# Two hybrid layers: gated delta, HGRN, latent attention, modulated norms and feed-forward

A Trainium2 kernel in Tile, and a series of changes to it. Each change is traced through the code, then its result is given.

The kernel runs two layers over 640 tokens of width 1024, held as two halves of 320 columns. Weights for `gemm` are streamed by `weights`, split into an F32R high and low part, and multiplied on TensorE in three accumulating passes; ScalarE and VectorE evacuate PSUM and do the elementwise work. Large blocks come from the `region` pool, whose tags `h`, `r`, `w0` and `w1` have 8, 12, 7 and 7 slots, and PSUM tiles come in tags of two banks each. `run` calls `setup`, loads and normalises the halves, calls `start`, then calls `layer` twice. Dependences between tile accesses, in the order of the code, give semaphore waits.

## The inputs

The reference program's inputs, by name, type and shape:

~~~text
x_prompt: float32 [1, 128, 1024]
x_sample: float32 [1, 512, 1024]
cache_mla_ckv: float32 [1, 2, 128, 256]
cache_mla_krope: float32 [1, 2, 128, 64]
state_gdn: float32 [1, 2, 2, 4, 64, 64]
state_hgrn: float32 [1, 2, 2, 4, 64, 64]
c: float32 [1, 1024]
c_ctx: float32 [1024]
w_ada: float32 [2, 1024, 6144]
b_ada: float32 [2, 6144]
g_pre_mix: float32 [2, 1024]
g_post_mix: float32 [2, 1024]
g_pre_ffn: float32 [2, 1024]
g_post_ffn: float32 [2, 1024]
w_in: float32 [2, 1024, 3024]
w_out: float32 [2, 1024, 1024]
gdn_conv_w: float32 [2, 768, 5]
gdn_a_log: float32 [2, 2, 4]
gdn_dt_bias: float32 [2, 2, 4]
gdn_norm_w: float32 [2, 64]
hgrn_lb: float32 [2, 256]
hgrn_norm_w: float32 [2, 64]
mla_q_norm_w: float32 [2, 384]
mla_w_uq: float32 [2, 384, 768]
mla_kv_norm_w: float32 [2, 256]
mla_w_ukv: float32 [2, 256, 1024]
w_ffn_in: float32 [2, 1024, 5632]
w_ffn_out: float32 [2, 2816, 1024]
~~~

## The kernel

This version passes the check below. Parts that the changes do not touch are left out, as marked.

~~~python
import math
from contextlib import ExitStack
import numpy as np
import concourse.bass as bass
import concourse.tile as tile
from concourse import mybir
F32 = mybir.dt.float32
F32R = mybir.dt.float32r
U32 = mybir.dt.uint32
AF = mybir.ActivationFunctionType
ALU = mybir.AluOpType
AX = mybir.AxisListType
L = 2
D = 1024
KD = 8
TS, TP, TC = 512, 128, 128
NT = TS + TP
HALF = NT // 2
NC = NT // 64
NCS = TS // 64
NFF = 22
EPS = 1e-6
FLOOR = 1e-30
HALVES = ((0, HALF), (HALF, NT), (HALF, TS), (TS, NT))
SEGS = (((0, HALF, 0),), ((HALF, TS, 0), (TS, NT, 1)), ((HALF, TS, 0),), ((TS, NT, 1),))
BASE = (0, HALF, HALF, HALF)
WHOLE = tuple(enumerate(HALVES[:2]))
def local(piece):
    a, b = HALVES[piece]
    return slice(a - BASE[piece], b - BASE[piece])
QSCALE = 192 ** -0.5
HP = (slice(0, 64), slice(64, 128))
BUFS = {"h": 8, "r": 12, "w0": 7, "w1": 7}
NRAW = 3
WK = 4
WPRI = 20000
ORDER = "g0 g1 i0|2*e0 i1+L0|2*m0+e1 P0|f0 a0|m1+f1"
ALAG, BLAG = 3, 1
NSP, NFILL, NPACE = 6, 8, 8
AD0, AD1 = 7, 7
SPRI = 5000
NKEEP = 6
GR = (1, 2), (1, 2)
MPRI = 8000
HPRI = 0
KPRI = 0
CPRI = 8000
T_Q, T_K, T_V, T_Z = 0, 1, 2, 3
W_AB = 8
FIRST = ((W_AB, ("g0", "g1")), (T_Z, ("g0", "g1")))
W_HG = 9
W_CQ = 19
W_CKV = 22
N_WIN = 24
V_GPM, V_GOM, V_GPF, V_GOF, V_BADA = 0, 8, 16, 24, 32
V_CONV, V_GNW, V_HNW, V_QNW, V_KNW = 80, 110, 111, 112, 115
V_ALOG, V_DT = 117, 121
NVEC = 125
C_ID, C_OBD, C_L, C_U, C_GM, C_LU = 0, 128, 256, 512, 640, 1024
C_SEL, C_PERM, C_DUP = 1152, 1168, 1296
NCST = 1552
def shape_constants():
# ... lines 63 to 66 left out
    c[:, C_ID:C_ID + 128] = np.eye(128)
    c[:, C_OBD:C_OBD + 128] = same
    c[:, C_L:C_L + 128] = same & (t[:, None] > t[None, :])
    c[:, C_L + 128:C_L + 256] = same & (t[:, None] < t[None, :])
    i = np.arange(64)
    c[:, C_U:C_U + 64] = t[:, None] <= i[None, :]
    c[:, C_U + 64:C_U + 128] = t[:, None] >= i[None, :]
    r, q = t[:, None], i[None, :]
    c[:, C_GM:C_GM + 64] = r == q
    for n, b in enumerate((2, 4, 8, 16, 32)):
        blk = (r // (2 * b)) == (q // (2 * b))
        lo = blk & ((r // b) % 2 == 1) & ((q // b) % 2 == 0)
# ... lines 79 to 95 left out
def rope_tables():
    rows = TS // 64
    row = np.repeat(np.arange(rows, dtype=np.float32), 64)
    col = np.tile(np.arange(64, dtype=np.float32), rows)
# ... lines 100 to 110 left out
def gview(arr, g):
    return arr[:, g, 0:NCS] if g < 2 else arr[:, :, NCS:NC]
def pview(t, g):
    if g < 2:
        return t.rearrange("p (c t) -> p c t", t=64)
    return t[:, 0:256].rearrange("p (d c t) -> p d c t", d=2, t=64)
def flat3(ap):
    return ap.rearrange("p c t -> p (c t)")
def all_mask(m):
    return m.unsqueeze(2).to_broadcast([128, 2, NC, 64])
def all_scal(s):
    return s.unsqueeze(3).to_broadcast([128, 2, NC, 64])
def units(g):
    if g < 2:
        return [(g, c, c * 64) for c in range(NCS)]
    return [(d, NCS + c, (d * 2 + c) * 64) for d in range(2) for c in range(NC - NCS)]
def two(ap, i0, i1):
    st = i1 - i0
    if st > 0:
        return ap[:, i0:i1 + 1:st]
    return ap[:, i0:(i1 - 1 if i1 > 0 else None):st]
class Builder:
    def __init__(self, ctx, tc, I, O, dbg=None):
        self.tc, self.nc, self.I, self.O = tc, tc.nc, I, O
        self.dbg = dbg
        mk = lambda n, **k: ctx.enter_context(tc.tile_pool(name=n, bufs=1, **k))
        self.cp = mk("const")
        self.rp = mk("region")
        self.wp = mk("weights")
        self.sp = mk("small")
        self.pp = mk("psum", space=bass.MemoryType.PSUM)
        self.dp = mk("dram", space=bass.MemoryType.DRAM)
# ... lines 143 to 145 left out
    def nm(self, s):
        self.uid += 1
        return f"{s}_{self.uid}"
    def blk(self, shape, dt=F32, tag=None):
        tag = tag or self.btag
        return self.rp.tile(list(shape), dt, tag=tag, name=self.nm(tag), bufs=BUFS[tag])
    def use(self, ptag, btag):
        self.ptag, self.btag = ptag, btag
    def small(self, tag, shape, bufs=1, dt=F32):
        return self.sp.tile(shape, dt, tag=tag, name=self.nm(tag), bufs=bufs)
    def ps(self, shape=(128, 512), tag=None):
        tag = tag or self.ptag
        if tag == "g":
            self.alt = 1 - getattr(self, "alt", 0)
            tag = f"g{self.alt}"
        return self.pp.tile(list(shape), F32, tag=tag, name=self.nm("m"), bufs=2)
    def tap(self, name, ap):
        if self.dbg is not None:
            self.dbg(self.nc, name, ap)
    def setup(self):
        nc, I = self.nc, self.I
        nc.scalar.preload_act_table_set("natural_log_exp_and_others")
        ct = self.small("ct", [128, KD, 2])
        nc.sync.dma_start(out=ct, in_=I["cT"])
        self.cst = self.cp.tile([128, NCST], F32, name="cst")
        nc.sync.dma_start(out=self.cst[:, 0:C_OBD], in_=I["cst"][:, 0:C_OBD])
        self.vec = self.cp.tile([128, L, NVEC], F32, name="vec")
        nc.sync.dma_start(out=self.vec, in_=I["vecs"])
        c = self.cst
        self.ident = c[:, C_ID:C_ID + 128]
        self.obd = c[:, C_OBD:C_OBD + 128]
        self.Lm = c[:, C_L:C_L + 256].rearrange("p (d j) -> p d j", d=2)
        self.U = c[:, C_U:C_U + 128].rearrange("p (d j) -> p d j", d=2)
        self.GM = c[:, C_GM:C_GM + 384].rearrange("p (b j) -> p b j", b=6)
        self.lo16, self.up16 = c[:, C_LU:C_LU + 64], c[:, C_LU + 64:C_LU + 128]
        self.sel = c[:, C_SEL:C_SEL + 16].rearrange("p (h j) -> p h j", h=2)
        self.perm = c[:, C_PERM:C_PERM + 128]
        self.dup = c[:, C_DUP:C_DUP + 256].rearrange("p (r j) -> p r j", r=2)
        self.onesD = self.cp.tile([128, 128], F32, name="onesD")
        nc.vector.memset(self.onesD, 1.0 / D)
        self.epst = self.cp.tile([128, 1], F32, name="epst")
        nc.vector.memset(self.epst, EPS)
        self.onet = self.cp.tile([128, 1], F32, name="onet")
        nc.vector.memset(self.onet, 1.0)
        self.drP = [self.dp.tile([8, 2 * NC, 16, 16], F32, name=f"drP{i}") for i in range(2)]
        self.drT = [self.dp.tile([8, 2 * NC, 16, 16], F32, name=f"drT{i}") for i in range(2)]
        self.xd = [self.dp.tile([128, KD, NT], F32, name=f"xd{i}") for i in range(3)]
        self.mods, self.mod = {}, {}
        e = self.small("ce", [128, KD, 2])
        nc.scalar.activation(e, ct, AF.Exp, scale=-1.0)
        nc.vector.tensor_scalar_add(e, e, 1.0)
        nc.vector.reciprocal(e, e)
        self.sc = self.cp.tile([128, KD, 32], F32, name="silu_c")
        nc.vector.memset(self.sc, 0.0)
        nc.vector.tensor_tensor(out=self.sc[:, :, 0:2], in0=ct, in1=e, op=ALU.mult)
        lb = self.small("lbe", [128, L, 2])
        nc.sync.dma_start(out=lb, in_=I["lb"])
        mxl = self.small("lbm", [128, 2])
        nc.vector.tensor_tensor(out=mxl, in0=lb[:, 0], in1=lb[:, 1], op=ALU.max)
        for l in range(L):
            nc.vector.tensor_tensor(out=lb[:, l], in0=lb[:, l], in1=mxl, op=ALU.subtract)
        nc.scalar.activation(lb, lb, AF.Exp)
        sm = self.small("lbs", [128, 2])
        nc.vector.tensor_tensor(out=sm, in0=lb[:, 0], in1=lb[:, 1], op=ALU.add)
        nc.vector.reciprocal(sm, sm)
        self.lb = self.cp.tile([128, L, 2], F32, name="lbounds")
        self.lb1 = self.cp.tile([128, L, 2], F32, name="lbounds1")
        g = self.small("lbg", [128, L, 2])
        for l in range(L):
            nc.vector.tensor_tensor(out=g[:, l], in0=lb[:, l], in1=sm, op=ALU.mult)
# ... lines 216 to 219 left out
    def ada(self, l, groups, tag, btag, depth):
# ... lines 221 to 223 left out
        if l not in self.mods:
            self.mods[l] = self.small("mods", [128, 48, 2], bufs=2)
        mods = self.mods[l]
        for ng in groups:
# ... lines 228 to 238 left out
            unit += 1
            nc.scalar.activation(row, acc, AF.Copy)
            tp = self.ps(tag=tag)
            for b in range(4):
# ... lines 243 to 250 left out
    def start(self, xs, tag, btag, depth):
# ... lines 252 to 257 left out
        for f in range(2):
            acc = self.ps((64, 512), tag)
            for k in range(KD):
                for q in range(2):
                    raw = ring[unit // 2 % depth][:, unit % 2]
                    unit += 1
                    nc.sync.dma_start(out=raw, in_=I["w_ada"][0, 0, k, f + 2 * q])
                    nc.tensor.matmul(acc[32 * q:32 * q + 32, :], lhsT=self.sc[:, k, :], rhs=raw,
                                     start=(k == 0), stop=(k == KD - 1), tile_position=(0, 32 * q))
            row = self.small("row", [64, 512], bufs=1)
            nc.scalar.activation(row, acc, AF.Copy)
            tp = self.ps((128, 4, 2, 32), tag)
            for b in range(4):
                nc.tensor.transpose(tp[:, b].rearrange("p q r -> p (q r)"), row[:, b * 128:(b + 1) * 128], self.ident[0:64, 0:64])
            md = self.small("md", [128, 2, 4, 2], bufs=2)
            for q in range(2):
                nc.vector.tensor_tensor(out=md[:, q], in0=tp[:, :, q, 0:2],
                                        in1=bada[:, q, f].unsqueeze(2).to_broadcast([128, 4, 2]), op=ALU.add)
            G = self.small("mg", [128, 4, 2], bufs=2)
            nc.vector.tensor_scalar_add(G, md[:, 1], 1.0)
            nc.vector.tensor_tensor(out=G, in0=G, in1=gpm[:, f].unsqueeze(2).to_broadcast([128, 4, 2]), op=ALU.mult)
            for s in range(2):
                self.modulate(xs[s], h[s], G, md[:, 0], s, f * 4)
        nc.sync.dma_start(out=self.cst[:, C_OBD:], in_=I["cst"][:, C_OBD:])
        return h
    def ada_end(self, l, ng):
        nc = self.nc
        mods = self.mods[l]
        def gv(off):
            return self.vec[:, l, off:off + 8].unsqueeze(2).to_broadcast([128, 8, 2])
        def gain(nme, sc, off):
            t = self.small(nme, [128, 8, 2], bufs=2)
            nc.vector.tensor_scalar_add(t, sc, 1.0)
            nc.vector.tensor_tensor(out=t, in0=t, in1=gv(off), op=ALU.mult)
            return t
        def gate(nme, gt, off):
            t = self.small(nme, [128, 8, 2], bufs=2)
            nc.vector.tensor_tensor(out=t, in0=gt, in1=gv(off), op=ALU.mult)
            return t
        m = self.mod.setdefault(l, {})
        if ng == 0:
            m["sh1"] = mods[:, 0:8]
            m["G1"] = gain("G1", mods[:, 8:16], V_GPM)
        if ng == 1:
            m["sh2"] = mods[:, 24:32]
            m["P1"] = gate("P1", mods[:, 16:24], V_GOM)
        if ng == 2:
            m["G2"] = gain("G2", mods[:, 32:40], V_GPF)
            m["P2"] = gate("P2", mods[:, 40:48], V_GOF)
    def after(self, inst, earlier):
        dep = mybir.DependencyInfo(mybir.DependencyClass.NoSync, mybir.DependencyReason.DATA)
        self.tc.add_manual_dep(inst.ins, earlier.ins.name, dep, reason="activation table order")
    def rstd_from(self, dst, src, scale=1.0):
        nc = self.nc
        ln = nc.scalar.activation(dst, src, AF.Ln, bias=self.epst, scale=scale)
        if self.table is not None:
            self.after(ln, self.table)
            self.table = None
        nc.scalar.activation(dst, dst, AF.Exp, scale=-0.5)
    def stat(self, btag):
        return self.blk([128, 4, HALF], tag=btag)
    def stat_add(self, st, src, k, sl=slice(0, HALF)):
        nc = self.nc
        t = st[:, 1 + k % 2, sl] if k else st[:, 0, sl]
        nc.scalar.activation(t, src, AF.Square)
        if k:
            nc.vector.tensor_tensor(out=st[:, 0, sl], in0=st[:, 0, sl], in1=t, op=ALU.add)
    def stat_end(self, st, tag, sl=slice(0, HALF)):
        ps = self.ps((128, sl.stop - sl.start), tag)
        self.nc.tensor.matmul(ps, lhsT=self.onesD, rhs=st[:, 0, sl], start=True, stop=True)
        rs = st[:, 3, sl]
        self.rstd_from(rs, ps)
        return rs
    def wide(self, btag, dt=F32):
        ts = [self.blk([128, 4, HALF], dt, btag) for _ in range(2)]
        return lambda k: ts[k // 4][:, k % 4]
    def x_load(self, src, half, btag):
        a, b = HALVES[half]
        ts = [self.blk([128, 4, HALF], tag=btag) for _ in range(2)]
        for g in range(2):
            self.nc.sync.dma_start(out=ts[g], in_=src[:, 4 * g:4 * g + 4, a:b])
        return ts, (lambda k: ts[k // 4][:, k % 4])
    def x_store(self, dst, half, ts):
        a, b = HALVES[half]
        for g in range(2):
            self.nc.sync.dma_start(out=dst[:, 4 * g:4 * g + 4, a:b], in_=ts[g])
    def unit(self, x, half, tag, btag):
        st = self.stat(btag)
        for k in range(KD):
            self.stat_add(st, x(k), k)
        rs = self.stat_end(st, tag)
        for k in range(KD):
            self.nc.vector.tensor_tensor(out=x(k), in0=x(k), in1=rs, op=ALU.mult)
    def modulate(self, x, h, G, sh, half, k0):
        nc = self.nc
        h0 = HALVES[half][0]
        for i in range(4):
            xk, hk, lk = x(k0 + i), h[0](k0 + i), h[1](k0 + i)
            for (a, b, s) in SEGS[half]:
                v, hi = xk[:, a - h0:b - h0], hk[:, a - h0:b - h0]
                nc.scalar.activation(hi, v, AF.Identity, bias=sh[:, i, s:s + 1], scale=G[:, i, s:s + 1])
                nc.vector.tensor_scalar(out=v, in0=v, scalar1=G[:, i, s:s + 1], scalar2=sh[:, i, s:s + 1], op0=ALU.mult, op1=ALU.add)
            nc.vector.tensor_tensor(out=lk, in0=xk, in1=hk.bitcast(F32), op=ALU.subtract)
    def norm_mod(self, x, st, G, sh, half, tag):
# ... lines 362 to 365 left out
        for k in range(KD):
            u = self.small("u", [128, HALF], bufs=2)
            for (a, b, s) in SEGS[half]:
                a, b = a - h0, b - h0
# ... lines 370 to 378 left out
    def post_norm(self, x, y, st, P, piece, tag, nxt=None):
        nc = self.nc
        sl = local(piece)
        rs = self.stat_end(st, tag, sl)
        for k in range(KD):
            for (a, b, s) in SEGS[piece]:
                v = y(k)[:, a - BASE[piece]:b - BASE[piece]]
                nc.vector.scalar_tensor_tensor(out=v, in0=v, scalar=P[:, k, s:s + 1], in1=st[:, 3, a - BASE[piece]:b - BASE[piece]],
                                               op0=ALU.mult, op1=ALU.mult)
            nc.vector.tensor_tensor(out=x(k)[:, sl], in0=x(k)[:, sl], in1=y(k)[:, sl], op=ALU.add)
            if nxt is not None:
                self.stat_add(nxt, x(k), k)
    def split(self, hi, lo, src):
        self.nc.scalar.activation(hi, src, AF.Copy)
        self.nc.vector.tensor_tensor(out=lo, in0=src, in1=hi.bitcast(F32), op=ALU.subtract)
    def weights(self, dram, nk, keep=None, again=False):
        nc = self.nc
        with self.tc.high_priority(offset=WPRI):
            raw = self.wp.tile([128, WK * 128], F32, tag="raw", name=self.nm("raw"), bufs=NRAW)
            wh = self.wp.tile([128, WK, 128], F32R, tag="wh", name=self.nm("wh"), bufs=2)
            wl = keep if keep is not None else self.wp.tile([128, WK, 128], F32R, tag="wl", name=self.nm("wl"), bufs=2)
            r3 = raw.rearrange("p (k n) -> p k n", n=128)
            nc.sync.dma_start(out=r3[:, :nk], in_=dram)
            if again:
                nc.scalar.activation(wh[:, :nk], r3[:, :nk], AF.Copy)
            else:
                self.split(wh[:, :nk], wl[:, :nk], r3[:, :nk])
        return wh, wl
    def gemm_acc(self, ps, dram, rhs, nk, k0, keep=None, again=False):
        n = min(WK, nk - k0)
        wh, wl = self.weights(dram[:, k0:k0 + n], n, None if keep is None else keep[:, k0:k0 + n], again)
        for k in range(n):
            kk = k0 + k
            for i, (w, e) in enumerate(((wh, 0), (wh, 1), (wl, 0))):
                for h in ps:
                    self.nc.tensor.matmul(ps[h], lhsT=w[:, k], rhs=rhs(e, kk, h),
                                          start=(kk == 0 and i == 0), stop=(kk == nk - 1 and i == 2))
    def gemm_ps(self, halves, tags=("g0", "g1")):
        return {h: self.pp.tile([128, HALVES[h][1] - HALVES[h][0]], F32, tag=tags[h % 2], name=self.nm("g"), bufs=2) for h in halves}
    def gemm(self, dram, rhs, nk, halves=(0, 1), keep=None, again=False):
        ps = self.gemm_ps(halves)
        for k0 in range(0, nk, WK):
            self.gemm_acc(ps, dram, rhs, nk, k0, keep, again)
        return ps
    def out(self, ps, dst):
        for h, p in ps.items():
            a, b = HALVES[h]
            self.nc.scalar.activation(dst[:, a:b], p, AF.Copy)
    def log_sigmoid(self, dst, src, t):
        nc = self.nc
        nc.scalar.activation(t, src, AF.Abs)
        nc.scalar.activation(t, t, AF.Exp, scale=-1.0)
        nc.scalar.activation(t, t, AF.Ln, bias=self.onet)
        nc.vector.scalar_tensor_tensor(out=dst, in0=src, scalar=0.0, in1=t, op0=ALU.min, op1=ALU.subtract)
    def gates(self, l, ps):
        nc = self.nc
        mkab = self.mkab
        for h, (a, b) in WHOLE:
            nc.scalar.activation(mkab[0:80, a:b], ps[h][0:80], AF.Copy)
        ab = self.ps((128, NC, 8))
        for c in range(NC):
            for hp in range(2):
                nc.tensor.matmul(ab[hp * 64:hp * 64 + 64, c], lhsT=mkab[64:80, c * 64:c * 64 + 64],
                                 rhs=self.sel[64:80, hp], start=True, stop=True)
        abv = ab.rearrange("p c (y n) -> p y n c", y=2)
        def bc(ap):
            return ap.unsqueeze(2).to_broadcast([128, 4, NC])
        xa = self.small("ga_x", [128, 2, 4, NC])
        nc.vector.tensor_tensor(out=xa[:, 0], in0=abv[:, 0], in1=bc(self.vec[:, l, V_DT:V_DT + 4]), op=ALU.add)
        nc.vector.tensor_scalar_mul(xa[:, 1], abv[:, 1], -1.0)
        t = self.small("ga_t", [128, 2, 4, NC])
        nc.scalar.activation(t, xa, AF.Abs)
        nc.scalar.activation(t, t, AF.Exp, scale=-1.0)
        nc.scalar.activation(t, t, AF.Ln, bias=self.onet)
        nc.vector.scalar_tensor_tensor(out=t, in0=xa, scalar=0.0, in1=t, op0=ALU.max, op1=ALU.add)
        beta = self.small("beta", [128, 4, NC])
        nc.scalar.activation(beta, t[:, 1], AF.Exp, scale=-1.0)
        na = self.small("ga_n", [128, 4])
        nc.scalar.activation(na, self.vec[:, l, V_ALOG:V_ALOG + 4], AF.Exp)
        nc.vector.tensor_scalar_mul(na, na, -1.0)
        g = self.small("gates", [128, 4, NC])
        nc.vector.tensor_tensor(out=g, in0=t[:, 0], in1=bc(na), op=ALU.mult)
        cg = self.ps((128, 3, 4, NC))
        for d in range(2):
            for pr in range(2):
                u = pr * 2 + d
                nc.tensor.matmul(cg[:, 0, u], lhsT=self.Lm[:, d], rhs=g[:, u], start=True, stop=True)
                nc.tensor.matmul(cg[:, 2, u], lhsT=self.Lm[:, 1 - d], rhs=g[:, u], start=True, stop=True)
        nc.tensor.matmul(cg[:, 1].rearrange("p n c -> p (n c)"), lhsT=self.obd, rhs=g.rearrange("p n c -> p (n c)"),
                         start=True, stop=True)
        eg = self.small("eg", [128, 3, 4, NC])
        nc.vector.tensor_tensor(out=eg[:, 2], in0=cg[:, 2], in1=g, op=ALU.add)
        nc.scalar.activation(eg[:, 0:2], cg[:, 0:2], AF.Exp)
        nc.scalar.activation(eg[:, 2], eg[:, 2], AF.Exp)
        nc.vector.tensor_scalar_mul(eg[:, 2], eg[:, 2], -1.0)
        nc.vector.tensor_tensor(out=eg[:, 0], in0=eg[:, 0], in1=beta, op=ALU.mult)
        self.g, self.beta, self.btail, self.egl, self.ngc = g, beta, eg[:, 0], eg[:, 1], eg[:, 2]
        self.tap(f"g{l}", g)
        self.tap(f"beta{l}", beta)
    def conv(self, l, ps, j, cb, acc):
        nc = self.nc
        for a in (0, TS + 2, NT + 4):
            nc.gpsimd.memset(cb[:, a:a + 2], 0.0)
        nc.scalar.activation(cb[:, 2:2 + HALF], ps[0], AF.Copy)
        nc.scalar.activation(cb[:, 2 + HALF:2 + TS], ps[1][:, 0:TS - HALF], AF.Copy)
        nc.scalar.activation(cb[:, 4 + TS:4 + NT], ps[1][:, TS - HALF:HALF], AF.Copy)
        w = lambda i: self.vec[:, l, V_CONV + j * 5 + i:V_CONV + j * 5 + i + 1]
        nc.vector.tensor_scalar_mul(acc, cb[:, 0:NT + 2], w(0))
        for i in range(1, 5):
            nc.vector.scalar_tensor_tensor(out=acc, in0=cb[:, i:i + NT + 2], scalar=w(i), in1=acc, op0=ALU.mult, op1=ALU.add)
    def token_major(self, srcs, dsts):
        nc = self.nc
        n = len(srcs)
        jobs = [(w, i) for w in range(n) for i in range(NCS // 2)] + [(w, NCS // 2) for w in range(n)]
        e = 0
        while jobs:
            w0, i0 = jobs[0]
            if i0 < NCS // 2:
                cur, jobs = jobs[:4], jobs[4:]
            else:
                cur, jobs = jobs, []
            t = self.ps((128, len(cur), 128))
            for k, (w, i) in enumerate(cur):
                nc.tensor.transpose(t[:, k], srcs[w](i), self.ident)
            for cp in range(2):
                for hp in range(2):
                    s = t[cp * 64:cp * 64 + 64, :, hp * 64:hp * 64 + 64]
                    if i0 < NCS // 2:
                        outs = [(dsts[w0][hp * 64:hp * 64 + 64, cp:NCS:2], s)]
                    else:
                        outs = [(dsts[w][hp * 64:hp * 64 + 64, NCS + cp], s[:, k]) for k, (w, i) in enumerate(cur)]
                    for o_, s_ in outs:
                        e += 1
                        if e % 3:
                            nc.scalar.activation(o_, s_, AF.Copy)
                        else:
                            nc.vector.tensor_copy(o_, s_)
    def gdn_raw(self, l, pr, inp, KQ, VT):
        nc = self.nc
        segs = ((0, TS, 0), (TS, NT, 2))
        for j in (T_Z, T_K, T_Q, T_V):
# ... lines 520 to 535 left out
                    nc.vector.tensor_tensor(out=VT[:, 0, a:b], in0=acc[:, a + o:b + o], in1=e[:, a + o:b + o], op=ALU.mult)
                continue
            nc.vector.tensor_tensor(out=acc, in0=acc, in1=e, op=ALU.mult)
            nc.scalar.activation(e, acc, AF.Square)
            for a, b, o in segs:
                ss = self.ps((128, b - a))
                nc.tensor.matmul(ss, lhsT=self.obd, rhs=e[:, a + o:b + o], start=True, stop=True)
                self.rstd_from(e[:, a + o:b + o], ss)
                c0, c1 = a // 64, b // 64
                nc.vector.scalar_tensor_tensor(
                    out=KQ[:, 1 - j, c0:c1], in0=acc[:, a + o:b + o].rearrange("p (c t) -> p c t", t=64),
                    scalar=0.125 if j == T_Q else 1.0, in1=e[:, a + o:b + o].rearrange("p (c t) -> p c t", t=64),
                    op0=ALU.mult, op1=ALU.mult)
        self.tap(f"KQ{l}{pr}", KQ)
    def gdn_main(self, l, pr, KQ, VT):
        nc = self.nc
        u0 = pr * 2
        flat = lambda ap: ap.rearrange("p d c t -> p (d c t)")
        beta, btail, egl, ngc, g = (ap[:, u0:u0 + 2] for ap in (self.beta, self.btail, self.egl, self.ngc, self.g))
        E = self.blk([128, 2, NC, 64])
        EG = self.blk([128, 2, NC, 64])
        gU = self.blk([128, 2, NC, 64])
        nc.vector.tensor_tensor(out=gU, in0=all_mask(self.U), in1=all_scal(g), op=ALU.mult)
        for gi in range(3):
            for which, dst in ((0, E), (1, EG)):
                t = self.ps()
                if gi < 2:
                    r = gU[:, gi, 0:NCS].rearrange("p c t -> p (c t)")
                    nc.tensor.matmul(t, lhsT=self.Lm[:, gi] if which == 0 else self.obd, rhs=r, start=True, stop=True)
                elif which == 0:
                    for d in range(2):
                        nc.tensor.matmul(t[:, d * 128:d * 128 + 128], lhsT=self.Lm[:, d],
                                         rhs=gU[:, d, NCS:].rearrange("p c t -> p (c t)"), start=True, stop=True)
                else:
                    nc.tensor.matmul(pview(t, 2), lhsT=self.obd, rhs=gU[:, :, NCS:], start=True, stop=True)
                nc.scalar.activation(gview(dst, gi), pview(t, gi), AF.Exp)
        P = self.blk([128, 2, NC, 64])
        nc.vector.tensor_tensor(out=P, in0=E, in1=all_scal(beta), op=ALU.mult)
        nc.vector.tensor_tensor(out=E, in0=E, in1=all_mask(self.U), op=ALU.mult)
        for c0 in range(0, NC, 4):
            n = min(4, NC - c0)
            t = self.ps((128, n, 2, 64))
            for c in range(n):
                for h in HP:
                    nc.tensor.matmul(t[h, c], lhsT=KQ[h, 0, c0 + c], rhs=KQ[h, :, c0 + c], start=True, stop=True)
            for w, dst in ((0, P), (1, E)):
                for d in range(2):
                    o = dst[:, d, c0:c0 + n]
                    nc.vector.tensor_tensor(out=o, in0=o, in1=t[:, :, w], op=ALU.mult)
        att = E
        self.tap(f"P{l}{pr}", P)
        self.tap(f"att{l}{pr}", att)
        drP, drT = self.drP[pr], self.drT[pr]
        for gp in range(8):
            b = gp % 4
            nc.sync.dma_start(out=drP[gp].rearrange("u j i -> j u i"),
                              in_=P[gp * 16:gp * 16 + 16].rearrange("p d c t -> p (d c) t")[:, :, b * 16:b * 16 + 16])
        lanes = self.blk([128, 2, 2, 16, 16])
        LN, W = lanes[:80, 0], lanes[:80, 1]
        lanes2 = self.blk([128, 2, 2, 16, 16])
        A = lanes2[:80, 0]
# ... lines 597 to 599 left out
        X = self.blk([128, 2, NC, 64])
# ... lines 601 to 618 left out
        K_, V = KQ[:, 1], VT[:, 0].rearrange("p (c t) -> p c t", t=64)
        self.token_major([lambda i: KQ[:, 0, 2 * i:2 * i + 2].rearrange("p c t -> p (c t)"), lambda i: VT[:, 0, i * 128:i * 128 + 128]], [K_, V])
        QD = EG
        PZ = self.blk([128, 2, NC, 64])
# ... lines 623 to 626 left out
        Y = self.blk([128, 2, NC, 64])
        nc.vector.transpose(flat(Y), flat(X))
        TR = self.blk([128, 2, NC, 64])
        fs_ = lambda ap, w: ap.rearrange("p c (b f i) -> p (c b) f i", b=2, f=2)[:, :, w]
        for w in range(2):
            nc.vector.tensor_copy(fs_(TR[:, 0], w), fs_((X[:, 0], Y[:, 1])[w], w))
            nc.vector.tensor_copy(fs_(TR[:, 1], w), fs_((X[:, 1], Y[:, 0])[w], w))
        grp = ((0, NCS), (NCS, NC))
        for a, b in grp:
            t = self.ps((128, b - a, 64))
            for c in range(a, b):
                for h in HP:
                    nc.tensor.matmul(t[h, c - a], lhsT=Pc[h, c], rhs=TR[h, 0, c], start=True, stop=True)
            nc.scalar.activation(Z[:, a:b], t, AF.Copy, scale=-1.0)
            t = self.ps((128, b - a, 64))
            for c in range(a, b):
                for h in HP:
                    nc.tensor.matmul(t[h, c - a], lhsT=TR[h, 1, c], rhs=Z[h, c], start=True, stop=True)
            nc.vector.copy_predicated(X[:, 0, a:b], msk(self.lo16, b - a).bitcast(U32), t)
            nc.vector.copy_predicated(Y[:, 1, a:b], msk(self.up16, b - a).bitcast(U32), t)
        T0, T1 = X[:, 0], Y[:, 1]
        R = self.blk([128, 2, NC, 64])
# ... lines 649 to 651 left out
        for c in range(NC):
            for b in (0, 64):
                lo, up = slice(b, b + 32), slice(b + 32, b + 64)
                nc.tensor.matmul(t[up, c], lhsT=P[lo, 0, c, 32:64], rhs=T0[lo, c, 0:32], start=True, stop=True)
                nc.tensor.matmul(t[lo, c], lhsT=P[up, 1, c, 0:32], rhs=T1[up, c, 32:64], start=True, stop=True)
        Ws = Z[:, :, 0:32]
        nc.scalar.activation(Ws, t, AF.Copy)
        t = self.ps((128, NC, 32))
        for c in range(NC):
            for b in (0, 64):
                lo, up = slice(b, b + 32), slice(b + 32, b + 64)
                nc.tensor.matmul(t[lo, c], lhsT=Ws[up, c], rhs=R[up, 0, c, 32:64], start=True, stop=True)
                nc.tensor.matmul(t[up, c], lhsT=Ws[lo, c], rhs=R[lo, 1, c, 0:32], start=True, stop=True)
        for b in (0, 64):
            lo, up = slice(b, b + 32), slice(b + 32, b + 64)
            nc.vector.tensor_scalar_mul(R[lo, 0, :, 32:64], t[lo], -1.0)
            nc.scalar.activation(R[up, 1, :, 0:32], t[up], AF.Copy, scale=-1.0)
        self.tap(f"R{l}{pr}", R)
        SH = self.blk([128, 2, NC, 64])
        VN = self.blk([128, 2, NC, 64])
# ... lines 672 to 675 left out
        bc2 = lambda ap: ap.unsqueeze(2).to_broadcast([128, 2, 64])
        nc.sync.dma_start(out=two(SHf, 0, NC + NCS - 1), in_=self.I["gst"][l, :, :, pr])
        nc.vector.memset(two(SHf, NCS, 2 * NC - 1), 0.0)
        for step in range(NCS):
            for c0, n in ((0, NCS), (NCS, NC - NCS)):
                if step >= n:
                    continue
# ... lines 683 to 686 left out
                for d in range(2):
                    for h in HP:
                        nc.tensor.matmul(ks[h, d], lhsT=KQ[h, 0, cs[d]], rhs=SH[h, d, cs[d]], start=True, stop=True)
                r = self.small(f"st_r{pr}", [128, 2, 64], bufs=1)
                for d in range(2):
                    nc.vector.scalar_tensor_tensor(out=r[:, d], in0=ks[:, d], scalar=ngc[:, d, cs[d]:cs[d] + 1], in1=V[:, cs[d]],
                                                   op0=ALU.mult, op1=ALU.add)
                xx = self.ps((128, 2, 64))
                for d in range(2):
                    for h in HP:
                        nc.tensor.matmul(xx[h, d], lhsT=R[h, d, cs[d]], rhs=r[h, d], start=True, stop=True)
                if not (last and c0 == 0):
                    vt = self.small(f"st_v{pr}", [128, 2, 64], bufs=1)
                    nc.vector.tensor_tensor(out=vt, in0=xx, in1=bc2(two(bt, i0, i1)), op=ALU.mult)
                nc.vector.tensor_tensor(out=two(VNf, i0, i1), in0=xx, in1=bc2(two(bf, i0, i1)), op=ALU.mult)
                if last and c0 == 0:
                    continue
                ds = self.ps((128, 2, 64))
                for d in range(2):
                    for h in HP:
                        nc.tensor.matmul(ds[h, d], lhsT=K_[h, cs[d]], rhs=vt[h, d], start=True, stop=True)
                if last:
                    sto = self.small("stout", [128, 2, 64], bufs=2)
                for d in range(2):
                    dst = sto[:, d] if last else SH[:, d, cs[d] + 1 - 2 * d]
# ... lines 712 to 716 left out
    def mix_out(self, dst, terms):
        nc = self.nc
        for c0, c1 in ((0, NCS), (NCS, NC)):
            n = c1 - c0
            ot = self.ps((128, n * 64))
            for c in range(c0, c1):
                for h in HP:
                    o = ot[h, (c - c0) * 64:(c - c0) * 64 + 64]
                    ts = terms(h, c)
                    for i, (a, b) in enumerate(ts):
                        nc.tensor.matmul(o, lhsT=a, rhs=b, start=(i == 0), stop=(i == len(ts) - 1))
                yield
            nc.scalar.activation(dst[:, c0 * 64:c1 * 64], ot, AF.Copy)
    def hgrn_raw(self, l, pr, inp, st, halves):
        nc = self.nc
# ... lines 732 to 739 left out
        for half in halves:
            a, b = HALVES[half]
            u = self.small("u", [128, HALF], bufs=2)
            self.log_sigmoid(gate[:, a:b], ps[half], u)
            nc.scalar.activation(gate[:, a:b], gate[:, a:b], AF.Exp)
    def hgrn_main(self, l, pr, qv, f):
        nc = self.nc
        Q, VT = qv[:, 0], qv[:, 1]
        lb, lb1 = self.lb[:, l, pr:pr + 1], self.lb1[:, l, pr:pr + 1]
        grp = ((0, NCS), (NCS, NC))
        QP = self.blk([128, 2, NT])
        KS = self.blk([128, 2, NT])
# ... lines 752 to 757 left out
        nc.scalar.activation(f, f, AF.Exp)
        nc.scalar.activation(KS, KS, AF.Copy, scale=lb1)
        nc.scalar.activation(f, f, AF.Identity, scale=lb1, bias=lb)
        nc.vector.tensor_scalar_max(f, f, FLOOR)
        AV = self.blk([128, 2, NC, 64])
        att, VK = AV[:, 0], AV[:, 1]
        KT = self.blk([128, 2, NC, 64])
        self.token_major([lambda i: VT[:, i * 128:i * 128 + 128]], [VK])
        def halves_of(t, c, h, b):
            v = t[h, 0, c * 64:c * 64 + 64]
            return bass.AP(v.tensor, v.offset, [[v.ap[0][0], 64], [2 * b, 32 // b], [NT + b, 2], [1, b]])
        def merge(lhs, rhs, mask):
            for a, b in grp:
                t = self.ps((128, b - a, 64))
                for c in range(a, b):
                    for h in HP:
                        o = t[h, c - a]
                        r = rhs(c, h)
                        if len(r.shape) > 2:
                            o = o.rearrange("p (n s b) -> p n s b", n=r.shape[1], s=2)
                        nc.tensor.matmul(o, lhsT=lhs(c, h), rhs=r, start=True, stop=True)
                if mask is None:
                    nc.scalar.activation(att[:, a:b], t, AF.Copy)
                else:
                    nc.vector.copy_predicated(att[:, a:b], mask.unsqueeze(1).to_broadcast([128, b - a, 64]).bitcast(U32), t)
# ... lines 783 to 797 left out
        for bi in range(6):
            b = 1 << bi
            KM = pair[:, 1 - bi % 2]
            for s in range(2):
                nc.scalar.activation(sides(KM, b)[s], sides(KS[:, s], b)[s], AF.Copy)
            merge(lambda c, h: KM[h, cc(c)], lambda c, h: halves_of(QP, c, h, b), None if bi == 0 else self.GM[:, bi])
            if bi == 0:
                merge(lambda c, h: kd[h, cc(c)], lambda c, h: Q[h, cc(c)], self.GM[:, 0])
            T = prod[b]
# ... lines 807 to 816 left out
        SH = self.blk([128, 2, NC, 64])
# ... lines 818 to 854 left out
    def rms_tiles(self, l, raw, off, ss):
        nc = self.nc
        n = len(raw)
        for a, b in HALVES[:2]:
            ps = self.ps((128, HALF), "g")
            nc.tensor.matmul(ps, lhsT=self.onesD, rhs=ss[:, a:b], start=True, stop=True)
            rs = ss[:, a:b]
            self.rstd_from(rs, ps, scale=float(D) / (n * 128))
            for k in range(n):
                nc.vector.scalar_tensor_tensor(out=raw[k][:, a:b], in0=raw[k][:, a:b], scalar=self.vec[:, l, off + k:off + k + 1],
                                               in1=rs, op0=ALU.mult, op1=ALU.mult)
# ... lines 866 to 882 left out
    def mla_proj(self, l, ckv, cq):
        nc = self.nc
        I = self.I
# ... lines 886 to 919 left out
        V = [self.blk([128, 2, 512], tag="r") for j in range(3)]
# ... lines 921 to 929 left out
        for h in range(4):
            wh, wl = self.weights(I["w_uk"][l, h], 2)
            ps = [self.pp.tile([128, n], F32, tag=f"g{j}", name=self.nm("g"), bufs=2) for j, n in enumerate((TS, TC + TP))]
# ... lines 933 to 944 left out
        for kt in range(6):
            ps = self.pp.tile([128, 512], F32, tag=f"g{kt % 2}", name=self.nm("g"), bufs=2)
# ... lines 947 to 981 left out
    def attention(self, l, state, mix, heads):
# ... lines 983 to 986 left out
        def scores(i, h, qt):
# ... lines 988 to 990 left out
            P = ring["P"][:, i % 2]
# ... lines 992 to 1020 left out
        def spread(i, h, qt, P):
            if i % 2 == 0:
                ring["T"] = self.blk([128, 2, NT], tag="h")
            PT = ring["T"][:, i % 2]
# ... lines 1025 to 1062 left out
    def silu_mul(self, fs, pa, pb):
        nc = self.nc
        for h in pa:
            a, b = HALVES[h]
            u = self.small("su", [128, HALF], bufs=2)
            self.last_silu = nc.scalar.activation(u, pa[h], AF.Silu)
            nc.vector.tensor_tensor(out=u, in0=u, in1=pb[h], op=ALU.mult)
            self.split(fs[:, 0, a:b], fs[:, 1, a:b], u)
    def chain(self, job, steps):
        pace, names = job.split("*") if "*" in job else ("1", job)
        def run():
            for x in names.split("+"):
                g = steps[x[0]](int(x[1]))
                if g is not None:
                    yield from g
        return int(pace), run()
    def together(self, jobs):
        runs = [[n, g, (self.ptag, self.btag)] for n, g in jobs]
        while runs:
            for r in list(runs):
                self.use(*r[2])
                for _ in range(r[0]):
                    if next(r[1], runs) is runs:
                        runs.remove(r)
                        break
                r[2] = (self.ptag, self.btag)
    def layer(self, l, h):
# ... lines 1090 to 1114 left out
        def gdn(pr):
            self.use(f"c{pr}", f"w{pr}")
            gd[pr] = (rb([128, 2, NC, 64]), rb([128, 2, NT]))
            self.gdn_raw(l, pr, inp, *gd[pr])
            if pr == 0:
                fill(100)
            terms[pr] = self.gdn_main(l, pr, *gd[pr])
        def gdn_end(pr):
            self.use(f"c{pr}", f"w{pr}")
            KQ, VT = gd[pr]
            yield from self.mix_out(VT[:, 0], terms[pr])
            mix[pr] = self.finish_mixer(VT[:, 0], VT[:, 1], self.vec[:, l, V_GNW:V_GNW + 1], f"w{pr}")
        def mla_in():
            r = mb or [rb([128, 2, NT]) for _ in range(2)]
            st[0] = [r[0][:, 0], r[0][:, 1]], [r[1][:, 0], r[1][:, 1], r2[:, 0]]
            yield from self.mla_raw(l, st[0], inp, rb([128, 2, NT]))
        def mla():
            self.use("g", "h")
            st[1] = yield from self.mla_proj(l, *st[0])
        def hgrn_in(pr):
            if hs[pr] is None:
                if hg[0] is None:
                    hg[0] = rb([128, 2, NT])
                hs[pr] = (rb([128, 2, NT]), rb([128, 2, NT]), hg[0][:, pr])
                if not mb:
                    mb.extend(rb([128, 2, NT]) for _ in range(2))
                yield from self.hgrn_raw(l, pr, inp, hs[pr], (0, 1))
            else:
                yield from self.hgrn_raw(l, pr, inp, hs[pr], (1,))
        def hgrn(pr):
            self.use(f"c{pr}", f"w{pr}")
            terms[2 + pr] = yield from self.hgrn_main(l, pr, hs[pr][0], hs[pr][1])
        def hgrn_end(pr):
            self.use(f"c{pr}", f"w{pr}")
            yield from self.mix_out(hs[pr][0][:, 0], terms[2 + pr])
            mix[2 + pr] = self.finish_mixer(hs[pr][0][:, 0], hs[pr][2], self.vec[:, l, V_HNW:V_HNW + 1], f"w{pr}")
# ... lines 1151 to 1216 left out
    def run(self):
        self.setup()
        xs = [self.x_load(self.I["xT"], s, "r")[1] for s in range(2)]
        for s in range(2):
            self.unit(xs[s], s, f"c{s}", "w1")
        h = self.start(xs, "c0", "w0", 7)
        for l in range(L):
            h = self.layer(l, h)
def body(tc, I, O, dbg=None):
    with ExitStack() as ctx:
        Builder(ctx, tc, I, O, dbg).run()
# ... lines 1228 to 1235 left out
    def vec(n, cols):
        return f[n].reshape(L, cols, 128).transpose(2, 0, 1)
    def dup(v):
        return np.concatenate([v, v], axis=1).T[:, :, None]
    cw = f["gdn_conv_w"].reshape(L, 6, 128, 5).transpose(2, 0, 1, 3).reshape(128, L, 30)
    def perhead(v):
        o = v.reshape(L, 2, 2, 2).transpose(3, 0, 2, 1).reshape(2, L, 4)
        return np.repeat(o, 64, axis=0)
# ... lines 1244 to 1256 left out
    def take(n, i0, n_):
        return w[:, :, off[n][0] + i0:off[n][0] + i0 + n_]
# ... lines 1259 to 1267 left out
    def tiles(m):
        l, k, n = m.shape
        return m.reshape(l, k // 128, 128, n // 128, 128).transpose(0, 3, 2, 1, 4)
# ... lines 1271 to 1283 left out
    def st(v):
        return v[0].reshape(L, 2, 2, 2, 64, 64).transpose(0, 3, 4, 1, 2, 5).reshape(L, 128, 2, 2, 64)
# ... lines 1286 to 1290 left out
_OUTS = {"yT": (128, KD, NT), "ckv": (L, 128, 2, TP), "kr": (L, 64, TP), "gst": (L, 128, 2, 2, 64), "hst": (L, 128, 2, 2, 64)}
def results(r):
    y = np.asarray(r["yT"]).transpose(2, 1, 0).reshape(NT, D)
    ckv = np.asarray(r["ckv"]).transpose(0, 3, 2, 1).reshape(1, L, TP, 256)
    kr = np.asarray(r["kr"]).transpose(0, 2, 1)[None]
    def st(v):
        return np.ascontiguousarray(np.asarray(v).reshape(L, 2, 64, 2, 2, 64).transpose(0, 3, 4, 1, 2, 5).reshape(1, L, 2, 4, 64, 64))
    return (np.ascontiguousarray(y[None, TS:]), np.ascontiguousarray(y[None, :TS]), np.ascontiguousarray(ckv),
            np.ascontiguousarray(kr), st(r["gst"]), st(r["hst"]))
def kernel(**inputs):
# ... lines 1301 to 1304 left out
    for name, a in layout(inputs).items():
        arrays[f"in_{name}_dram"] = a
        I[name] = nc.dram_tensor(f"in_{name}_dram", a.shape, mybir.dt.from_np(a.dtype), kind="ExternalInput").ap()
    for name, shape in _OUTS.items():
        O[name] = nc.dram_tensor(f"out_{name}_dram", shape, F32, kind="ExternalOutput").ap()
# ... lines 1310 to 1314 left out
~~~

## The check

Each version is built for the chip and then run in the instruction-level simulator with its race detector on. The run must end, and the outputs must be finite and agree with the reference within bounds. A version can fail by a data race (a PSUM bank conflict among them), a semaphore race, a deadlock, NaN or inf, wrong values, a read of memory that it has not written, or a refusal by the build. The simulator fills memory that was never written with NaN and refuses most reads of bytes that still belong to an earlier tile. Tile gives a tile its slot at its first write; tiles of one tag take their slots in the order in which the code first writes them, while other ready work may be reordered; a deadlock over slots is found when the kernel is built.

## Change 1, to the kernel above

This one passes the check and is taken as given; a later change starts from it.

~~~diff
--- before.py
+++ after.py
@@ -279,6 +279,10 @@
             for s in range(2):
                 self.modulate(xs[s], h[s], G, md[:, 0], s, f * 4)
         nc.sync.dma_start(out=self.cst[:, C_OBD:], in_=I["cst"][:, C_OBD:])
+        cr = self.cp.tile([128, 384], F32R, name="cstr")
+        nc.scalar.activation(cr[:, 0:256], self.cst[:, C_L:C_L + 256], AF.Copy)
+        nc.scalar.activation(cr[:, 256:384], self.cst[:, C_OBD:C_OBD + 128], AF.Copy)
+        self.LmR, self.obdR = cr[:, 0:256].rearrange("p (d j) -> p d j", d=2), cr[:, 256:384]
         return h
     def ada_end(self, l, ng):
         nc = self.nc
~~~

## Change 2, on top of change 1

~~~diff
--- before.py
+++ after.py
@@ -34,6 +34,7 @@
 NRAW = 3
 WK = 4
 WPRI = 20000
+GPRI = 8000
 ORDER = "g0 g1 i0|2*e0 i1+L0|2*m0+e1 P0|f0 a0|m1+f1"
 ALAG, BLAG = 3, 1
 NSP, NFILL, NPACE = 6, 8, 8
@@ -476,6 +477,10 @@
         nc.scalar.activation(eg[:, 2], eg[:, 2], AF.Exp)
         nc.vector.tensor_scalar_mul(eg[:, 2], eg[:, 2], -1.0)
         nc.vector.tensor_tensor(out=eg[:, 0], in0=eg[:, 0], in1=beta, op=ALU.mult)
+        gh = self.small("gh", [128, 4, NC], dt=F32R)
+        gl = self.small("gl", [128, 4, NC], dt=F32R)
+        self.split(gh, gl, g)
+        self.g2 = gh, gl
         self.g, self.beta, self.btail, self.egl, self.ngc = g, beta, eg[:, 0], eg[:, 1], eg[:, 2]
         self.tap(f"g{l}", g)
         self.tap(f"beta{l}", beta)
@@ -558,20 +563,25 @@
         beta, btail, egl, ngc, g = (ap[:, u0:u0 + 2] for ap in (self.beta, self.btail, self.egl, self.ngc, self.g))
         E = self.blk([128, 2, NC, 64])
         EG = self.blk([128, 2, NC, 64])
-        gU = self.blk([128, 2, NC, 64])
-        nc.vector.tensor_tensor(out=gU, in0=all_mask(self.U), in1=all_scal(g), op=ALU.mult)
+        gU = []
+        for part in self.g2:
+            gU.append(self.blk([128, 2, NC, 64], F32R))
+            nc.vector.tensor_tensor(out=gU[-1], in0=all_mask(self.U), in1=all_scal(part.bitcast(F32)[:, u0:u0 + 2]), op=ALU.mult)
         for gi in range(3):
             for which, dst in ((0, E), (1, EG)):
                 t = self.ps()
-                if gi < 2:
-                    r = gU[:, gi, 0:NCS].rearrange("p c t -> p (c t)")
-                    nc.tensor.matmul(t, lhsT=self.Lm[:, gi] if which == 0 else self.obd, rhs=r, start=True, stop=True)
-                elif which == 0:
+                for i, gu in enumerate(gU):
+                    st, sp = i == 0, i == 1
+                    if gi < 2:
+                        r = gu[:, gi, 0:NCS].rearrange("p c t -> p (c t)")
+                        nc.tensor.matmul(t, lhsT=self.LmR[:, gi] if which == 0 else self.obdR, rhs=r, start=st, stop=sp)
+                    elif which == 1:
+                        nc.tensor.matmul(pview(t, 2), lhsT=self.obdR, rhs=gu[:, :, NCS:], start=st, stop=sp)
+                if gi == 2 and which == 0:
                     for d in range(2):
-                        nc.tensor.matmul(t[:, d * 128:d * 128 + 128], lhsT=self.Lm[:, d],
-                                         rhs=gU[:, d, NCS:].rearrange("p c t -> p (c t)"), start=True, stop=True)
-                else:
-                    nc.tensor.matmul(pview(t, 2), lhsT=self.obd, rhs=gU[:, :, NCS:], start=True, stop=True)
+                        for i, gu in enumerate(gU):
+                            nc.tensor.matmul(t[:, d * 128:d * 128 + 128], lhsT=self.LmR[:, d],
+                                             rhs=gu[:, d, NCS:].rearrange("p c t -> p (c t)"), start=i == 0, stop=i == 1)
                 nc.scalar.activation(gview(dst, gi), pview(t, gi), AF.Exp)
         P = self.blk([128, 2, NC, 64])
         nc.vector.tensor_tensor(out=P, in0=E, in1=all_scal(beta), op=ALU.mult)
~~~

The change splits `g` into F32R parts `gh` and `gl`, builds one `gU` block from each, and sums both parts' products in PSUM with `LmR` and `obdR`. Two things are to be checked: whether the seven slots of `w0` and `w1` suffice for the order of first writes with one more block, and whether each accumulation group in `t` finishes before another `start` clears its bank.

First writes in `gdn_main` now run: two `gU` blocks, `E`, `EG`, then `P`. Each `gU` block has seven readers, all matmuls in the `gi` loop: four for `gi < 2`, one for `which == 1`, two over `d`. Inside that span four of the tag's seven slots are held here. At `TR`'s first write, `P`, `X`, `Y` and `PZ` still have reads ahead, so five slots are held there already in the version it starts from; blocks carried through can hold at most two. Four plus two fits seven. From `P` on both `gU` blocks have no reader left, so later first writes meet the same live set, and waits for their slots point backward.

Each `t` of 512 fp32 columns is one 2 KiB bank. For `gi < 2` and `which == 1`, part 0 starts and part 1 adds and stops. For `gi == 2` and `which == 0`, `d` is the outer loop, so both parts of `d` = 0 finish before `d` = 1 starts. The Trainium skill's PSUM page says a start clears bits, not data, so the first 128 columns survive until the `Exp`.

Verdict: it passes the check.

Result: the version passed the check.

## Change 3, on top of change 2

~~~diff
--- before.py
+++ after.py
@@ -180,6 +180,10 @@
         self.GM = c[:, C_GM:C_GM + 384].rearrange("p (b j) -> p b j", b=6)
         self.lo16, self.up16 = c[:, C_LU:C_LU + 64], c[:, C_LU + 64:C_LU + 128]
         self.sel = c[:, C_SEL:C_SEL + 16].rearrange("p (h j) -> p h j", h=2)
+        cr = self.cp.tile([128, 384], F32R, name="cstr")
+        nc.scalar.activation(cr[:, 0:256], c[:, C_L:C_L + 256], AF.Copy)
+        nc.scalar.activation(cr[:, 256:384], c[:, C_OBD:C_OBD + 128], AF.Copy)
+        self.LmR, self.obdR = cr[:, 0:256].rearrange("p (d j) -> p d j", d=2), cr[:, 256:384]
         self.perm = c[:, C_PERM:C_PERM + 128]
         self.dup = c[:, C_DUP:C_DUP + 256].rearrange("p (r j) -> p r j", r=2)
         self.onesD = self.cp.tile([128, 128], F32, name="onesD")
~~~

The change adds to `setup` a `cstr` tile, two copies into it from `self.cst` and the views `self.LmR` and `self.obdR`, while the same lines in `start` stay. Two things are to be checked: whether the second `cstr` tile can get a slot in the one-buffer `const` pool, and whether the `C_L` and `C_OBD` columns are written before the copies in `setup` read them.

`mk` opens `const` with `bufs=1`, and both allocations read `cr = self.cp.tile([128, 384], F32R, name="cstr")`, so the two tiles ask for one slot. The first tile's accesses are the two copies in `setup`. `start` binds `self.LmR` and `self.obdR` to the second tile before `run` reaches `layer`, so `gdn_main` reads only the second. The first is released after its two copies, and the second can take the slot without a circle.

Between the allocation of `self.cst` and the new copies, `setup` writes it once: `nc.sync.dma_start(out=self.cst[:, 0:C_OBD], ...)`, columns 0 to 127. The first copy reads columns 256 to 511 and the second 128 to 255. Those are filled by the DMA to `self.cst[:, C_OBD:]` near the end of `start`, which `run` calls after `setup`.

A read waits for writes that stand before it in the code; this DMA stands after, so it waits for the copies instead. The first copy therefore reads columns of `cst` that have not been written yet, and the simulator refuses it. On a chip the junk would land in a tile whose views are replaced before use.

Verdict: it reads memory that it has not written, or goes out of bounds.

Result: the version read memory that it had not written, or went out of bounds.

~~~text
RuntimeError: Attempt to read data for sbuf tensor cst_75 (id: 7) accessed memory that's uninitialized
~~~

## Change 4, on top of change 2

~~~diff
--- before.py
+++ after.py
@@ -180,6 +180,10 @@
         self.GM = c[:, C_GM:C_GM + 384].rearrange("p (b j) -> p b j", b=6)
         self.lo16, self.up16 = c[:, C_LU:C_LU + 64], c[:, C_LU + 64:C_LU + 128]
         self.sel = c[:, C_SEL:C_SEL + 16].rearrange("p (h j) -> p h j", h=2)
+        cr = self.cp.tile([128, 384], F32R, name="cstr")
+        nc.scalar.activation(cr[:, 0:256], c[:, C_L:C_L + 256], AF.Copy)
+        nc.scalar.activation(cr[:, 256:384], c[:, C_OBD:C_OBD + 128], AF.Copy)
+        self.LmR, self.obdR = cr[:, 0:256].rearrange("p (d j) -> p d j", d=2), cr[:, 256:384]
         self.perm = c[:, C_PERM:C_PERM + 128]
         self.dup = c[:, C_DUP:C_DUP + 256].rearrange("p (r j) -> p r j", r=2)
         self.onesD = self.cp.tile([128, 128], F32, name="onesD")
@@ -280,10 +284,6 @@
             for s in range(2):
                 self.modulate(xs[s], h[s], G, md[:, 0], s, f * 4)
         nc.sync.dma_start(out=self.cst[:, C_OBD:], in_=I["cst"][:, C_OBD:])
-        cr = self.cp.tile([128, 384], F32R, name="cstr")
-        nc.scalar.activation(cr[:, 0:256], self.cst[:, C_L:C_L + 256], AF.Copy)
-        nc.scalar.activation(cr[:, 256:384], self.cst[:, C_OBD:C_OBD + 128], AF.Copy)
-        self.LmR, self.obdR = cr[:, 0:256].rearrange("p (d j) -> p d j", d=2), cr[:, 256:384]
         return h
     def ada_end(self, l, ng):
         nc = self.nc
~~~

The change moves the allocation of `cstr`, its two copies from `self.cst` and the views `self.LmR` and `self.obdR` from the end of `start` into `setup`. Two things are to be checked: whether the columns of `self.cst` from `C_OBD` on are written before the moved copies read them, and whether `LmR` and `obdR` hold the loaded masks when `gdn_main` uses them.

`C_OBD` is 128, and `setup` loads `self.cst` with `nc.sync.dma_start(out=self.cst[:, 0:C_OBD], ...)`, which covers columns 0 to 127. From that line to the moved copies nothing else in `setup` writes the tile. The first copy reads `c[:, C_L:C_L + 256]`, columns 256 to 511; the second reads columns 128 to 255. The DMA to `self.cst[:, C_OBD:]` stayed near the end of `start`, and `run` calls `self.setup()` first.

The scheduler orders a read and a write of the same bytes of a tile as the code lists them. The copies thus have no write of their columns to wait for, and the later DMA waits for the copies to finish reading. The first copy takes in 256 columns of `cst` that no instruction has written, and the simulator stops there.

`LmR` and `obdR` are views of `cr`, not of `cst`, and `cr` has no write besides these two copies. The masks arriving in `start` never reach it. On a chip `gdn_main` would multiply both parts of `gU` by stale bytes, so `E` and `EG` would be wrong; the refused read comes before that.

Verdict: it reads memory that it has not written, or goes out of bounds.

Result: the version read memory that it had not written, or went out of bounds.

~~~text
RuntimeError: Attempt to read data for sbuf tensor cst_75 (id: 7) accessed memory that's uninitialized
~~~
